# A change to a kernel

A Trainium2 kernel in raw Bass. Each change is traced through the code before it is run; then its result is given, and at the end why.

## The inputs

From the reference program:

~~~python
D_MODEL = 1024
BATCH = 1
SEQ = 1024
DEPTH = 2
ROPE_THETA = 10000.0
NORM_EPS = 1e-6
Q_BLOCK = 128
DIFF_HEADS = 4
DIFF_HEAD_DIM = 64
DIFF_QK_WIDTH = DIFF_HEADS * 2 * DIFF_HEAD_DIM
DIFF_WIDTH = DIFF_HEADS * 2 * DIFF_HEAD_DIM
DIFF_SUBLN_EPS = 1e-5
MLA_HEADS = 4
MLA_NOPE_DIM = 64
MLA_ROPE_DIM = 32
MLA_V_DIM = 64
MLA_Q_RANK = 256
MLA_KV_RANK = 128
MLA_WIDTH = MLA_HEADS * MLA_V_DIM
RET_HEADS = 4
RET_QK_DIM = 64
RET_V_DIM = 64
RET_CHUNK = 128
RET_QK_WIDTH = RET_HEADS * RET_QK_DIM
RET_WIDTH = RET_HEADS * RET_V_DIM
RET_GN_EPS = 1e-6
MIX_WIDTH = DIFF_WIDTH + MLA_WIDTH + RET_WIDTH
IN_SIZES = (DIFF_QK_WIDTH, DIFF_QK_WIDTH, DIFF_WIDTH,
            MLA_Q_RANK, MLA_KV_RANK, MLA_ROPE_DIM,
            RET_QK_WIDTH, RET_QK_WIDTH, RET_WIDTH, RET_WIDTH)
IN_COLS = sum(IN_SIZES)
FFN_HIDDEN = -(-8 * D_MODEL // (3 * 256)) * 256
kernel_name = "hybrid_diff_mla_retention_block"
_drawn_inputs = setup_inputs
def setup_inputs(seed: int = 0) -> dict:
    key = jax.random.key(seed)
    ks = jax.random.split(key, 24)
    f32 = jnp.float32
    L = DEPTH
    def dense(k, shape, fan_in):
        return jax.random.normal(k, shape, f32) * (fan_in ** -0.5)
    def gain(k, shape):
        return 1.0 + 0.01 * jax.random.normal(k, shape, f32)
    x = jax.random.normal(ks[0], (BATCH, SEQ, D_MODEL), f32)
    positions = (jnp.arange(SEQ, dtype=jnp.int32)[None, :]
                 + jax.random.randint(ks[1], (BATCH, 1), 0, 1024, dtype=jnp.int32))
    return {
        "x": x,
        "positions": positions,
        "attn_norm": gain(ks[2], (L, D_MODEL)),
        "w_in": dense(ks[3], (L, D_MODEL, IN_COLS), D_MODEL),
        "diff_lam_q1": 0.1 * jax.random.normal(ks[4], (L, DIFF_HEAD_DIM), f32),
        "diff_lam_k1": 0.1 * jax.random.normal(ks[5], (L, DIFF_HEAD_DIM), f32),
        "diff_lam_q2": 0.1 * jax.random.normal(ks[6], (L, DIFF_HEAD_DIM), f32),
        "diff_lam_k2": 0.1 * jax.random.normal(ks[7], (L, DIFF_HEAD_DIM), f32),
        "diff_subln": gain(ks[8], (L, 2 * DIFF_HEAD_DIM)),
        "mla_q_norm": gain(ks[9], (L, MLA_Q_RANK)),
        "mla_w_uq": dense(ks[10], (L, MLA_Q_RANK, MLA_HEADS * (MLA_NOPE_DIM + MLA_ROPE_DIM)), MLA_Q_RANK),
        "mla_kv_norm": gain(ks[11], (L, MLA_KV_RANK)),
        "mla_w_ukv": dense(ks[12], (L, MLA_KV_RANK, MLA_HEADS * (MLA_NOPE_DIM + MLA_V_DIM)), MLA_KV_RANK),
        "ret_gn_w": gain(ks[13], (L, RET_WIDTH)),
        "ret_gn_b": 0.01 * jax.random.normal(ks[14], (L, RET_WIDTH), f32),
        "w_out": dense(ks[15], (L, MIX_WIDTH, D_MODEL), MIX_WIDTH),
        "ffn_norm": gain(ks[16], (L, D_MODEL)),
        "w_gate": dense(ks[17], (L, D_MODEL, FFN_HIDDEN), D_MODEL),
        "w_up": dense(ks[18], (L, D_MODEL, FFN_HIDDEN), D_MODEL),
        "w_down": dense(ks[19], (L, FFN_HIDDEN, D_MODEL), FFN_HIDDEN),
        "final_norm": gain(ks[20], (D_MODEL,)),
    }
def setup_inputs(seed=0):
    import zlib
    import numpy as np
    out = dict(_drawn_inputs(seed))
    spreads = {}
    factors = {'attn_norm': 3.706,
     'diff_subln': 7.842,
     'mla_q_norm': 8.0,
     'mla_kv_norm': 8.0,
     'ret_gn_w': 8.0,
     'ret_gn_b': 8.0,
     'ffn_norm': 6.233,
     'final_norm': 5.914}
    for name, (base, spread) in spreads.items():
        noise = np.random.default_rng([zlib.crc32(name.encode()), seed]).standard_normal(out[name].shape)
        drawn = base * np.exp(spread * noise) if base else spread * noise
        out[name] = jnp.asarray(drawn.astype(out[name].dtype))
    for name, factor in factors.items():
        out[name] = (out[name] * factor).astype(out[name].dtype)
    return out
~~~

## The kernel

This version passes the check below. Parts that the changes do not touch are left out, as marked.

~~~python
import math
from contextlib import ExitStack
import numpy as np
import concourse.bass as bass
from concourse import mybir
F32 = mybir.dt.float32
F32R = mybir.dt.float32r
I32 = mybir.dt.int32
ALU = mybir.AluOpType
ACT = mybir.ActivationFunctionType
AX_X = mybir.AxisListType.X
P = 128
DEPTH = 2
SEQ = 1024
D = 1024
T = SEQ // P
KD = D // P
DESC = range(T - 1, -1, -1)
DIFF_HEADS, DIFF_DIM = 4, 64
MLA_HEADS, NOPE, ROPE, MLA_V = 4, 64, 32, 64
MLA_QK = NOPE + ROPE
Q_RANK, KV_RANK = 256, 128
RET_HEADS, RET_DIM = 4, 64
RET_PAIRS = RET_HEADS // 2
FFN = 2816
HALF = FFN // 2
PAIRS = HALF // P
KH = KD // 2
DIFF_W = DIFF_HEADS * 2 * DIFF_DIM
RET_W = RET_HEADS * RET_DIM
# ... lines 31 to 35 left out
MIX_RET = DIFF_W + MLA_HEADS * MLA_V
# ... lines 37 to 40 left out
CH_DIFF, CH_MLA, CH_UKV, CH_RET, CH_OUT, CHUNKS = 0, 4, 5, 6, 8, 10
# ... lines 42 to 46 left out
PT_RINGS = sum(groups_of_four(t) for t in range(T))
NORM2_RINGS = 2 * KD + 2
RING = 2 * KD + 4 * (T + PT_RINGS) + (T + 4 * (T + PT_RINGS)) + 2 * T + 2 * KD + NORM2_RINGS
PARTS = 4
# ... lines 51 to 59 left out
    ring, after = 2 * KD, {}
# ... lines 61 to 67 left out
PER = dict(
    params_in=16 * 8, ret_in=16 * 3, x_saved=16, x_back0=16, x_back1=16, mix_in=16,
    w_in0=16 * (3 + 3 + 1 + 4 + 4 + 1), w_in1=16 * (3 + 3 + 4 + 1), w_gain=1, w_hi=PARTS * CHUNKS, w_lo=CHUNKS,
    lam=5, n_sq=2 * T, n_ms=5, n_rstd=5, n_xn=2 * T, tr_done=RING, tr_hi=RING - NORM2_RINGS, tr_free=RING - 1,
# ... lines 72 to 74 left out
    inv_sum=ATT_UNITS, lam_ratio=DIFF_HEADS * T, p_ready=DIFF_HEADS * T, pv_done=ATT_UNITS, o_free=ATT_UNITS,
    o_sq=DIFF_HEADS * T, o_ms=3 * DIFF_HEADS * T, o_rr=DIFF_HEADS * T, o_out=ATT_UNITS,
# ... lines 77 to 85 stand in the diff
    gu=7 * 2 * PAIRS,
    u_s1=2 * PAIRS, u_s2=2 * PAIRS, u_s3=2 * PAIRS, u_g0=2 * PAIRS, u_u1=2 * PAIRS, u_u0=2 * PAIRS, u_c=2 * PAIRS, u_g1=2 * PAIRS,
# ... lines 88 to 128 left out
def hybrid_block_kernel(nc, x, positions, attn_norm, w_in, diff_lam_q1, diff_lam_k1, diff_lam_q2, diff_lam_k2,
# ... lines 130 to 138 left out
    KB = 1024
    HT, WSLOT, XREG, EREG, MREG, CREG = 0, 64 * KB, 128 * KB, 160 * KB, 176 * KB, 200 * KB
    def sb(name, shape, dt, at):
        return nc.alloc_sbuf_tensor_at(name, shape, dt, offset=base + at)
# ... lines 143 to 158 left out
    X = sb("X", [P, T, D], F32, XREG)
    mixed_rows = sb("mixed_rows", [P, T, D], F32, XREG)
# ... lines 161 to 193 left out
    gn_w = sb("gn_w", [P, RET_W], F32, EREG + 2 * KB)
    gn_b = sb("gn_b", [P, RET_W], F32, EREG + 3 * KB)
# ... lines 196 to 199 left out
    rv = [sb(f"rv{i}", [P, 2, 2, RET_DIM], F32R, HT + (22 + i) * KB) for i in range(5)]
    r_z = [sb(f"r_z{n}", [P, 4 * P], F32, slots[1] + (16 + 2 * n) * KB if n < T else
              slots[1] + (12 + 2 * (n - T)) * KB if n < T + 2 else MREG + (2 * (n - T - 3) if n > T + 2 else 10) * KB)
           for n in range(2 * T)]
    r_ab = (sb("r_a", [P, 4, 2, 32], F32, slots[1] + 8 * KB + 512), sb("r_b", [P, 4, 2, 32], F32, slots[1] + 9 * KB + 512))
    r_rot = [z[:, 0:2 * P].rearrange("p (v d) -> p v d", v=4) for z in r_z]
    r_at = sb("r_at", [P, 2 * P], F32, HT + 38 * KB)
# ... lines 207 to 217 stand in the diff
        return (sb(name + "_hi", [P, KH, 512], F32R, at), sb(name + "_lo", [P, KH, 512], F32R, at + 8 * KB),
                sb(name + "_raw", [P, KH, 512], F32, at + 8 * KB))
    ht_hi_raw = sb("ht_hi_raw", [P, KD, SEQ], F32, HT)
    ht_lo_raw = sb("ht_lo_raw", [P, KD, SEQ], F32, HT + 32 * KB)
    h_t2, h_t3, h_t4 = (h_part(f"h_t{i}", HT + (96 + 16 * (i - 2)) * KB) for i in (2, 3, 4))
    first, second = slice(0, 512), slice(512, SEQ)
    low, high = slice(0, KH), slice(KH, KD)
# ... lines 225 to 260 left out
    def keep(name, shape, dt=F32):
        size = -(-4 * int(np.prod(shape[1:])) // 32) * 32
        at[0] += size
        return sb(name, shape, dt, at[0] - size)
    ident = keep("ident", [P, P])
    ident_r = keep("ident_r", [P, P], F32R)
    mask_r = keep("mask_r", [P, P], F32R)
    subln = keep("subln", [P, P])
    cos_d = keep("cos_d", [P, T, 32])
# ... lines 270 to 276 stand in the diff
        taken[0] += size
        cols = stats[:, taken[0] - size:taken[0]]
        if len(shape) == 1:
            return cols
        names = "abc"[:len(shape)]
        return cols.rearrange(f"p ({' '.join(names)}) -> p {' '.join(names)}", **dict(zip(names, shape)))
    xz = small(2, 4)
    cd = small(2)
    lam_const = small(2)
# ... lines 286 to 296 left out
    neg_max = small(2, 2)
    exp_sum = small(2, 2)
    inv_sum = small(4, 2)
    ratio = small(2)
    o_ss = small(2)
    o_ms = small(2)
    o_rs = small(2)
    o_rr = small(2)
    m_ss = small(2, T)
# ... lines 306 to 317 stand in the diff
    ctx = ExitStack()
    with ctx:
        ctx.enter_context(nc.allow_non_contiguous_dma(reason="columns of gains and positions, a few KB"))
        banks = ctx.enter_context(nc.psum_tensor("banks", [P, 8, 512], F32))
        S = {name: ctx.enter_context(nc.semaphore(name)) for name in PER}
# ... lines 323 to 330 left out
        NORM_BANKS = (4, 5, 6, 7)
        RET_INNER, RET_STATE, RET_OUT = (0, 1), 7, (2, 3)
# ... lines 333 to 338 left out
        MLA_UNITS = MLA_HEADS * T
        MLA_STEPS = range(MLA_UNITS + 3)
# ... lines 341 to 346 stand in the diff
            return 0 if chunk == CH_RET + 1 else chunk % 2
        block = ctx.enter_context(nc.Block())
        @block.sync
        def _(sp):
            sp.dma_start(consts[:], const_dram).then_inc(S["const_in"], 16)
            sp.dma_start(ident[:], const_dram[:, C_IDENT:C_IDENT + P]).then_inc(S["const_in"], 16)
            sp.dma_start(xz[:], const_dram[:, C_XZ:C_XZ + 8]).then_inc(S["const_in"], 16)
            sp.dma_start(cd[:], const_dram[:, C_CD:C_CD + 2]).then_inc(S["const_in"], 16)
            sp.dma_start(pos_int[:], positions.rearrange("b (t p) -> p (b t)", p=P)).then_inc(S["pos_in"], 16)
            for half in (1, 0):
                tiles = slice(4 * half, 4 * half + 4)
                sp.dma_start(X[:, tiles, :], x[0].rearrange("(t p) d -> p t d", p=P)[:, tiles, :]).then_inc(S[f"x_in{half}"], 16)
            const2 = const_dram[:, C_LAM:C_LAM + 2 * DEPTH].rearrange("p (l c) -> l p c", l=DEPTH)
            mixed = mixed_dram.rearrange("(t p) d -> t p d", p=P)
            with sp.Fori(0, DEPTH) as L:
# ... lines 362 to 425 left out
                arrives(gn_w[:], ret_gn_w[L].partition_broadcast(P), "ret_in")
                arrives(gn_b[:], ret_gn_b[L].partition_broadcast(P), "ret_in")
# ... lines 428 to 442 stand in the diff
                wuv = w_up[L].rearrange("(k p) n -> p k n", p=P)
                wdv = w_down[L].rearrange("(h k p) (c n) -> h c p k n", h=2, p=P, c=2)
                def load_gu(m, g, name):
                    cols = bass.ds(g * P + m * HALF, P)
                    dst = fw_a21[m][:] if name == "a21" else fw[m][name][2][:]
                    arrives(dst, (wgv if name[1] == "1" else wuv)[:, low if name[2] == "1" else high, cols], f"fw_in{m}")
# ... lines 449 to 460 left out
                sp.wait_ge(S["tr_done"], L * PER["tr_done"] + RING)
# ... lines 462 to 528 left out
        def _(pe):
# ... lines 530 to 540 left out
            with pe.Fori(0, DEPTH) as L:
# ... lines 542 to 552 left out
                def transpose_rows(tiles, ready, count, blocks=range(KD), n=4):
                    pe.wait_ge(S[ready], L * PER[ready] + count)
                    for k in blocks:
                        bank = take_ring(4)
                        for j in range(n):
                            tr = pe.transpose(bank[:, tokens(j)], tiles[:, j, tokens(k)], ident[:])
                        tr.then_inc(S["tr_done"], 1)
# ... lines 560 to 738 left out
                def ret_transpose(p, t):
                    n = p * T + t
                    pe.wait_ge(S["rope_sum"], L * PER["rope_sum"] + ROPE_RET + n + 1)
                    bank = take_ring()
                    pe.transpose(bank[:, tokens(0)], r_rot[n][:, 0:2, :].rearrange("p a d -> p (a d)"), ident[:])
                    pe.transpose(bank[:, tokens(1)], r_rot[n][:, 2:4, :].rearrange("p a d -> p (a d)"), ident[:]).then_inc(S["tr_done"], 1)
                    ret_ready[n] = ring[0]
                ret_ready = {}
                def ret_inner(p, t):
                    n = p * T + t
                    pe.wait_ge(S["tr_free"], L * PER["tr_free"] + ret_ready[n])
                    if n >= 1:
                        pe.wait_ge(S["r_at"], L * PER["r_at"] + n)
                    hi, lo = rt_hi[n % 3], rt_lo[n % 3]
                    for j in range(2):
                        at_ = slice(64 * j, 64 * j + 64)
                        mm = products(banks[:, RET_INNER[j], 0:P], split((hi[at_, 1, :], lo[at_, 1, :]), (hi[at_, 0, :], lo[at_, 0, :])))
                    mm.then_inc(S["ri_done"], 1)
                    if t < T - 1:
                        n_s = p * (T - 1) + t
                        pe.wait_ge(S["r_kzhi"], L * PER["r_kzhi"] + n + 1)
                        pe.wait_ge(S["r_kzlo"], L * PER["r_kzlo"] + n + 1)
                        pe.wait_ge(S["r_vlo"], L * PER["r_vlo"] + n + 1)
                        if n_s >= 1:
                            pe.wait_ge(S["r_st"], L * PER["r_st"] + n_s)
                        products(banks[:, RET_STATE, 0:P], split((rk_hi[n % 2][:], rk_lo[n % 2][:]), (rv[n % 5][:, :, 0, :], rv[n % 5][:, :, 1, :])))\
                            .then_inc(S["rs_done"], 1)
                def ret_output(p, t):
                    n = p * T + t
                    pe.wait_ge(S["r_athi"], L * PER["r_athi"] + n + 1)
                    pe.wait_ge(S["r_atlo"], L * PER["r_atlo"] + n + 1)
                    pe.wait_ge(S["r_vlo"], L * PER["r_vlo"] + n + 1)
                    if n >= 1:
                        pe.wait_ge(S["r_take"], L * PER["r_take"] + n)
# ... lines 773 to 775 left out
                    for j in range(2):
# ... lines 777 to 780 left out
                        for i, (hi, lo, sides) in enumerate(operands):
                            pe.matmul(banks[:, RET_OUT[j], 0:P].rearrange("p (c d) -> p c d", c=2), hi, sides, start=i == 0, stop=False)
                            mm = pe.matmul(banks[:, RET_OUT[j], 0:64], lo, sides[:, 0, :], start=False, stop=i == len(operands) - 1)
# ... lines 784 to 801 stand in the diff
                    pe.wait_ge(S["w_hi"], L * PER["w_hi"] + CH_OUT + c + 1)
                    pe.wait_ge(S["w_lo"], L * PER["w_lo"] + CH_OUT + c + 1)
                    for t in range(T):
# ... lines 805 to 807 left out
                        pairs = [pair for k in range(KD) for pair in
# ... lines 809 to 812 left out
                def transpose_last_tile():
                    pe.wait_ge(S["n_xn"], L * PER["n_xn"] + 2 * T)
                    for c in range(2):
# ... lines 816 to 818 left out
                        tr.then_inc(S["tr_done"], 1)
                    assert ring[0] == RING
                def gate_up(g, has_before):
                    for m in range(2):
                        order = gu_order(not has_before and m == 0)
                        for i, p in enumerate(order):
# ... lines 825 to 846 left out
                            if not has_before and m == 1 and p == 1:
                                pe.wait_ge(S["tr_free"], L * PER["tr_free"] + RING - 1)
# ... lines 849 to 857 left out
                for i in range(DN_STEPS):
                    p, k = DN_ORDER[i // PAIRS], i % PAIRS
                    pe.wait_ge(S["db_lo"], L * PER["db_lo"] + i + 1)
                    if k == 0:
# ... lines 862 to 867 left out
                        else:
                            taken = {2: "d_s1", 7: "d_s2", 5: "d_x11", 4: "d_s3", 3: "d_x22"}[p]
# ... lines 870 to 877 left out
        def _(act):
# ... lines 879 to 885 left out
            with act.Fori(0, DEPTH) as L:
# ... lines 887 to 901 left out
                def high_rows(half, gain, blocks=range(KD)):
                    for k in blocks:
                        r = round_ring()
                        act.activation(ht_hi[:, k, tokens(4 * half, 4)], banks[:, NORM_BANKS[r % 4], :], ACT.Copy,
                                       scale=gain[:, k:k + 1] if gain is not None else 1.0).then_inc(S["tr_hi"], 1)
                def weights(chunk, parts=range(PARTS)):
                    if chunk < CH_MLA:
                        w, n = w_diff[chunk % 2], 3 * (chunk // 2 + 1)
                    elif chunk == CH_MLA:
                        w, n = w_mla, 7
                    elif chunk == CH_UKV:
                        act.wait_ge(S["w_gain"], L * PER["w_gain"] + 1)
                        return round_weights(chunk, 16 * 10, [(w_uq[0][:], w_uq[2][:]), (w_ukv[0][:], w_ukv[2][:])], 2)
                    elif chunk < CH_OUT:
                        w, n = w_ret, (11, 15)[chunk % 2]
                    else:
                        w, n = w_o[chunk % 2], (16, 11)[chunk % 2]
                    step = KD // PARTS
                    round_weights(chunk, 16 * n, [(w[0][:, i * step:(i + 1) * step, :], w[2][:, i * step:(i + 1) * step, :])
                                                  for i in parts])
# ... lines 922 to 1023 left out
                def mla_qk(u):
# ... lines 1025 to 1027 left out
                    act.activation(mq_hi[:, tokens(t)], bank[:, 0:P], ACT.Copy, scale=MLA_SCALE)
                    act.activation(mk_hi[:, tokens(t)], bank[:, P:2 * P], ACT.Copy).then_inc(S["tr_hi"], 1)
                for u in range(3, T + 4):
                    if u <= T:
                        mla_high(u - 1)
                    if u < T + 2:
                        mla_up(u - 2)
# ... lines 1035 to 1047 stand in the diff
                        act.wait_ge(S["ri_done"], L * PER["ri_done"] + n - 1)
                        if rs_count(n - 1):
                            act.wait_ge(S["rs_done"], L * PER["rs_done"] + rs_count(n - 1))
                    act.activation(rk_hi[n % 2][:], r_rot[n][:, 2:4, :].rearrange("p a d -> p (a d)"), ACT.Copy)\
                        .then_inc(S["r_kzhi"], 1)
                def rs_count(n):
                    return n - n // T
                def ret_high(n):
                    r = round_ring()
                    if n >= 3:
                        act.wait_ge(S["ro_done"], L * PER["ro_done"] + n - 2)
                    act.activation(rt_hi[n % 3][:].rearrange("p b n -> p (b n)"), banks[:, TR_BANKS[r % 2], 0:2 * P], ACT.Copy)\
                        .then_inc(S["tr_hi"], 1)
                def ret_inner(n):
                    act.wait_ge(S["r_at"], L * PER["r_at"] + n + 1)
                    if n >= 2:
                        act.wait_ge(S["ro_done"], L * PER["ro_done"] + n - 1)
                    act.activation(r_at_hi[n % 2][:], r_at[:], ACT.Copy).then_inc(S["r_athi"], 1)
                    if n % T < T - 1:
                        i = rs_count(n)
# ... lines 1068 to 1080 stand in the diff
                        high_probs(DIFF_UNITS + a - 1, tile_of(a - 1), mpt_hi[(a - 1) % 2], 1)
                    if 0 <= a < MLA_UNITS:
                        exponentials(2 * DIFF_UNITS + a, mexpo[a % 2][:, 0:(tile_of(a) + 1) * P], a, 0, tile_of(a))
                    if a in ret_unit_at:
                        n = ret_unit_at[a]
                        act.wait_ge(S["z_done"], L * PER["z_done"] + Z_RET + n + 1)
                        act.activation(r_z[n][:], banks[:, Z_BANK, :], ACT.Copy).then_inc(S["z_free"], 1)
                    if a + T < MLA_UNITS:
                        mla_qk(a + T)
                    for p in range(RET_PAIRS):
                        if 0 <= a - ROUND_RET[p] < PARTS:
                            weights(CH_RET + p, [a - ROUND_RET[p]])
# ... lines 1093 to 1113 stand in the diff
                        if i < 3:
                            act.wait_ge(S[f"fw_in{m}"], L * PER[f"fw_in{m}"] + g * 64 + 64)
# ... lines 1116 to 1118 left out
                def evict_rows(dst, blocks, n=512):
                    for k in blocks:
                        r = round_ring()
                        st = act.activation(dst[:, k % KH, 0:n], banks[:, NORM_BANKS[r % 4], 0:n], ACT.Copy, scale=ffn_gain[:, k:k + 1])
                        st.then_inc(S["tr_free"], 1)
                def h_high(p, src, cols=slice(0, 512)):
                    act.activation(HX[p][0][:, :, cols], src[:, :, cols], ACT.Copy).then_inc(S["h_hi"], 1)
                gu_high(0, 0, HI_ORDER)
                for t in range(T):
                    square_rows(1, t, t, "out_add", T + t + 1)
                    if t == T - 3:
                        act.wait_ge(S["x_kept0"], L * PER["x_kept0"] + PER["x_kept0"])
                        evict_rows(f11, range(KH))
                        act.wait_ge(S["tr_free"], L * PER["tr_free"] + RING - NORM2_RINGS + KH)
                        h_high(1, f11[:])
                    if t == T - 2:
                        evict_rows(f21, range(KH, KD))
                        act.wait_ge(S["tr_free"], L * PER["tr_free"] + RING - NORM2_RINGS + 2 * KH)
                        h_high(2, f21[:])
                def evict_last_tile():
                    evict_rows(HX[3][2], range(KH, KD), 3 * P)
                    r = round_ring()
                    for k in range(KH):
                        st = act.activation(f12[:, k, late], banks[:, NORM_BANKS[r % 4], tokens(k)], ACT.Copy, scale=ffn_gain[:, k:k + 1])
                    st.then_inc(S["h_f32"], 1)
# ... lines 1144 to 1147 left out
                    act.wait_ge(S["tr_free"], L * PER["tr_free"] + RING - 1)
# ... lines 1149 to 1228 left out
        def _(dve):
# ... lines 1230 to 1256 left out
            with dve.Fori(0, DEPTH) as L:
# ... lines 1258 to 1267 left out
                def low_rows(half, gain, blocks=range(KD)):
                    for k in blocks:
                        r = low_ring()
                        at_ = tokens(4 * half, 4)
                        bank = banks[:, NORM_BANKS[r % 4], :]
                        hi = ht_hi[:, k, at_].bitcast(F32)
                        if gain is None:
                            lo = dve.tensor_tensor(ht_lo[:, k, at_], bank, hi, ALU.subtract)
                        else:
                            lo = dve.scalar_tensor_tensor(ht_lo[:, k, at_], bank, gain[:, k:k + 1], hi, ALU.mult, ALU.subtract)
                        lo.then_inc(S["tr_free"], 1)
# ... lines 1279 to 1431 left out
                def ret_rotate(n):
# ... lines 1433 to 1437 left out
                    rotate(r_z[n][:, 0:2 * P], r_ab[0], r_ab[1], n % T).then_inc(S["rope_ab"], 1)
                def ret_low_v(n):
                    dve.wait_ge(S["v_hi"], L * PER["v_hi"] + ROPE_RET + n + 1)
                    dve.tensor_tensor(rv[n % 5][:, :, 1, :], r_z[n][:, 2 * P:3 * P].rearrange("p (j d) -> p j d", j=2),
                                      rv[n % 5][:, :, 0, :].bitcast(F32), ALU.subtract).then_inc(S["r_vlo"], 1)
                def rs_count(n):
                    return n - n // T
                def ret_low(n):
                    r = low_ring()
                    dve.tensor_tensor(rt_lo[n % 3][:].rearrange("p b n -> p (b n)"), banks[:, TR_BANKS[r % 2], 0:2 * P],
                                      rt_hi[n % 3][:].rearrange("p b n -> p (b n)").bitcast(F32), ALU.subtract).then_inc(S["tr_free"], 1)
                def ret_inner(n):
# ... lines 1450 to 1452 left out
                    dve.wait_ge(S["ri_done"], L * PER["ri_done"] + n + 1)
                    if n >= 1:
                        dve.wait_ge(S["r_atlo"], L * PER["r_atlo"] + n)
                    dve.tensor_tensor(r_at[:].rearrange("p (j n) -> p j n", j=2), banks[:, 0:2, 0:P], causal[:].unsqueeze(1).to_broadcast([P, 2, P]), ALU.mult).then_inc(S["r_at"], 1)
                    if n % T < T - 1:
# ... lines 1458 to 1462 left out
                        if n % T == 0:
                            st = dve.tensor_copy(r_st[:], banks[:, RET_STATE, 0:P])
# ... lines 1465 to 1485 stand in the diff
                    if n % T < T - 1:
                        i = rs_count(n)
# ... lines 1488 to 1498 stand in the diff
                    if a < MLA_UNITS and a % T:
# ... lines 1500 to 1507 left out
                    if a - 1 in ret_unit_at:
# ... lines 1509 to 1527 stand in the diff
                        dve.wait_ge(S["gu"], L * PER["gu"] + g * 14 + (7 * m - 7))
                    a11, a12, a22, s1, s2, s3, s4 = (fw[m][n][2][:] for n in ("a11", "a12", "a22", "s1", "s2", "s3", "s4"))
                    done = L * PER["f_sum"] + g * 8 + 4 * m
                    dve.tensor_tensor(s1, fw_a21[m][:], a22, ALU.add).then_inc(S["f_sum"], 1)
# ... lines 1532 to 1535 left out
                    dve.tensor_tensor(s4, a12, s2, ALU.subtract).then_inc(S["f_sum"], 1)
                def h_low(p, src, n, cols=slice(0, 512)):
# ... lines 1538 to 1545 stand in the diff
                    if q % 4 == 0 and q < T:
                        dve.wait_ge(S[f"x_back{q // 4}"], L * PER[f"x_back{q // 4}"] + 16)
                    dve.wait_ge(S["out_done"], L * PER["out_done"] + q + 1)
                    dve.tensor_tensor(X[:, t, cols], X[:, t, cols], banks[:, q % 4, :], ALU.add).then_inc(S["out_add"], 1)
# ... lines 1550 to 1561 left out
                def h_sum(n, dst, a, b, cols=slice(0, 512)):
                    if n > 1:
                        dve.wait_ge(S["h_sum"], L * PER["h_sum"] + n - 1)
                    dve.tensor_tensor(dst[:, :, cols], a[:, :, cols], b[:, :, cols], ALU.subtract).then_inc(S["h_sum"], 1)
                def sums_of_halves():
                    dve.wait_ge(S["tr_free"], L * PER["tr_free"] + RING - 2 - KH)
                    h_sum(1, t1, f12, f11, early)
                    dve.wait_ge(S["tr_free"], L * PER["tr_free"] + RING - 2)
                    dve.wait_ge(S["tr_done"], L * PER["tr_done"] + RING)
                    h_sum(2, t2_raw, f22, t1, early)
                    for k in range(KH):
                        st = dve.tensor_scalar(f22[:, k, late], banks[:, NORM_BANKS[(RING - 1) % 4], tokens(k)], ffn_gain[:, KH + k:KH + k + 1],
                                               None, ALU.mult)
                    st.then_inc(S["tr_free"], 1)
                    dve.wait_ge(S["h_f32"], L * PER["h_f32"] + 1)
                    h_sum(3, t1, f12, f11, late)
                    dve.wait_ge(S["tr_free"], L * PER["tr_free"] + RING - 1)
# ... lines 1579 to 1710 left out
        def _(pool):
# ... lines 1712 to 1715 left out
            with pool.Fori(0, DEPTH) as L:
                def inverse_roots(norm, groups, done):
                    squared = norm * T
                    for i, (start, end) in enumerate(groups):
                        cols = slice(start, end)
# ... lines 1721 to 1728 left out
                def weights(chunk, parts=range(PARTS)):
                    if chunk == CH_UKV:
                        pool.wait_ge(S["w_hi"], L * PER["w_hi"] + PARTS * (chunk + 1))
                        pool.tensor_tensor(w_uq[1][:], w_uq[2][:], w_uq[0][:].bitcast(F32), ALU.subtract)
                        pool.tensor_tensor(w_ukv[1][:], w_ukv[2][:], w_ukv[0][:].bitcast(F32), ALU.subtract).then_inc(S["w_lo"], 1)
                        return
                    w = (w_diff[chunk % 2] if chunk < CH_MLA else w_mla if chunk == CH_MLA else
                         w_ret if chunk < CH_OUT else w_o[chunk % 2])
                    step = KD // PARTS
                    for i in parts:
                        pool.wait_ge(S["w_hi"], L * PER["w_hi"] + PARTS * chunk + i + 1)
                        k = slice(i * step, (i + 1) * step)
                        st = pool.tensor_tensor(w[1][:, k, :], w[2][:, k, :], w[0][:, k, :].bitcast(F32), ALU.subtract)
                        if i == PARTS - 1:
                            st.then_inc(S["w_lo"], 1)
# ... lines 1744 to 1781 left out
                def mla_k_rotation(units, kab):
# ... lines 1783 to 1785 left out
                    pool.tensor_tensor(m_k[:, units, :, NOPE:], a, b, ALU.add).then_inc(S["m_krope"], 1)
                def mla_q_rotation(t):
                    u = T - 1 - t
                    pool.wait_ge(S["m_qab"], L * PER["m_qab"] + u + 1)
                    pool.tensor_tensor(m_q[:, t, :, NOPE:], mq_a[:].rearrange("p h s d -> p h (s d)"), mq_b[:].rearrange("p h s d -> p h (s d)"),
                                       ALU.add).then_inc(S["m_qrope"], 1)
# ... lines 1792 to 1821 left out
                for step in range(MLA_UNITS + 3):
# ... lines 1823 to 1829 left out
                    if step - 1 in ret_unit_at:
                        n = ret_unit_at[step - 1]
                        pool.wait_ge(S["rope_ab"], L * PER["rope_ab"] + ROPE_RET + n + 1)
                        pool.tensor_tensor(r_rot[n], r_ab[0][:].rearrange("p v s d -> p v (s d)"),
                                           r_ab[1][:].rearrange("p v s d -> p v (s d)"), ALU.add).then_inc(S["rope_sum"], 1)
                    for p in range(RET_PAIRS):
                        if 0 <= step - ROUND_RET[p] < PARTS:
                            weights(CH_RET + p, [step - ROUND_RET[p]])
                def rs_count(n):
                    return n - n // T
                def ret_low_k(n):
                    b = n % 2
                    pool.wait_ge(S["r_kzhi"], L * PER["r_kzhi"] + n + 1)
                    pool.tensor_tensor(rk_lo[b][:], r_rot[n][:, 2:4, :].rearrange("p a d -> p (a d)"), rk_hi[b][:].bitcast(F32), ALU.subtract)\
                        .then_inc(S["r_kzlo"], 1)
# ... lines 1845 to 1880 stand in the diff
                    for p in gu_order(first):
                        name = GU_WEIGHT[p]
# ... lines 1883 to 1891 left out
                def add_down(p):
                    taken = {6: "d_s2", 7: "d_s3"}[p]
                    if p == 6:
                        pool.wait_ge(S["x_again"], L * PER["x_again"] + PER["x_again"])
                    for j in range(4):
                        pool.wait_ge(S[taken], L * PER[taken] + j + 1)
                        if p == 6:
                            pool.tensor_tensor(X[:, j, 512:D], X[:, j, 512:D], d_s2[:, j, :], ALU.add).then_inc(S["d_x12"], 1)
                        else:
                            for cols in (slice(0, 512), slice(512, D)):
                                pool.tensor_tensor(X[:, 4 + j, cols], X[:, 4 + j, cols], d_s1[:, j, :], ALU.add).then_inc(S["d_x2"], 1)
# ... lines 1903 to 1905 left out
            for i, t in enumerate(NORM_TILES):
                col = slice(t, t + 1)
                pool.wait_ge(S["f_sq"], i + 1)
                pool.tensor_scalar(row_ms[:, col], row_ss[:, col], 1.0 / D, NORM_EPS, ALU.mult, ALU.add).then_inc(S["f_ms"], 1)
# ... lines 1910 to 1937 left out
~~~

## The check

Each version is built for the chip and then run in the instruction-level simulator with its race detector on. The run must end, and the outputs must be finite and agree with the reference within bounds. A version can fail by a data race, a semaphore race, a deadlock, NaN or inf, wrong values, a read of memory that it has not written, or a refusal by the build. The simulator fills memory that was never written with NaN and refuses most reads of bytes that still belong to an earlier tile.

## Change 1, to the kernel above

~~~diff
--- before.py
+++ after.py
@@ -77,9 +77,9 @@
     mix_out0=8 * ATT_UNITS, mix_out1=8 * ATT_UNITS,
     m_sq=T, m_sq2=T, m_ms=2, m_rstd=2, m_kab=2, m_krope=3, u_done=T, m_nope=T, m_vhi=T, m_qab=T, u_free=T,
     m_qrope=T, m_cn=T,
-    r_vlo=2 * T, r_take=2 * T, r_nb=2 * T, r_kzhi=2 * T, r_kzlo=2 * T, ri_done=2 * T, r_at=2 * T, r_athi=2 * T, r_atlo=2 * T,
+    r_vlo=2 * T, r_take=2 * T, r_nb=T, r_gate=2 * T, r_kzhi=2 * T, r_kzlo=2 * T, ri_done=2 * T, r_at=2 * T, r_athi=2 * T, r_atlo=2 * T,
     ro_done=2 * T, rs_done=2 * (T - 1), r_st=2 * (T - 1), r_sthi=2 * (T - 1), r_stlo=2 * (T - 1),
-    r_bn=2 * T, r_mv=2 * T, r_ms=2 * T, r_rstd=2 * T, r_on=2 * T, r_gw=2 * T, r_gb=2 * T, r_mx=2 * T,
+    r_bn=2 * T, r_mv=2 * T, r_ms=T, r_rstd=T, r_on=2 * T, r_gw=T, r_gb=T, r_mx=T,
     out_done=2 * T, out_add=2 * T,
     x_kept0=16 * 4, x_kept1=16 * 4, h_f32=1, h_hi=9, h_sum=7, h_lo=9,
     fw_in0=16 * 4 * PAIRS, fw_in1=16 * 4 * PAIRS, f_sum=4 * 2 * PAIRS, f_hi=7 * 2 * PAIRS, f_lo=7 * 2 * PAIRS,
@@ -207,11 +207,9 @@
     r_at_hi = [sb(f"r_at_hi{i}", [P, 2 * P], F32R, HT + (8 + i) * KB) for i in range(2)]
     r_at_lo = [sb(f"r_at_lo{i}", [P, 2 * P], F32R, HT + (10 + i) * KB) for i in range(2)]
     r_st = sb("r_st", [P, P], F32, MREG + 13 * KB)
-    r_sum = [sb(f"r_sum{i}", [P, 2, RET_DIM], F32, MREG + 13 * KB + 512 + 512 * i) for i in range(2)]
+    r_sum = [sb(f"r_sum{i}", [P, 2, 2, RET_DIM], F32, HT + (35 + i) * KB) for i in range(3)]
     r_st2 = [sb(f"r_st2{i}", [P, 2, P], F32R, HT + (27 + i) * KB) for i in range(3)]
-    r_gate = [sb(f"r_gate{i}", [P, P], F32, MREG + 17 * KB + 512 * i) for i in range(6)]
-    r_norm = [sb(f"r_norm{i}", [P, P], F32, MREG + 20 * KB + 512 * i) for i in range(2)]
-    r_mx = [sb(f"r_mx{i}", [P, P], F32, MREG + 21 * KB + 512 * i) for i in range(2)]
+    r_norm = [sb(f"r_norm{i}", [P, 2, P], F32, MREG + (17 + i) * KB) for i in range(2)]
     rows, rows1 = sb("rows", [P, 4, D], F32, MREG), sb("rows1", [P, 4, D], F32, EREG)
     row_square = sb("row_square", [P, D], F32, MREG + 16 * KB)
     def h_part(name, at):
@@ -270,7 +268,7 @@
     sin_d = keep("sin_d", [P, T, 2, 32])
     cos_m = keep("cos_m", [P, T, 16])
     sin_m = keep("sin_m", [P, T, 2, 16])
-    stats = keep("stats", [P, 188])
+    stats = keep("stats", [P, 208])
     taken = [0]
     def small(*shape):
         size = int(np.prod(shape))
@@ -306,12 +304,12 @@
     m_msq = small(2, T)
     m_rs = small(2, T)
     bn = small(2, 2, 6)
-    mv = small(2, 2, 2)
-    r_rs = small(2, 2)
-    r_ms = small(2, 2)
-    r_nb = small(2, 2)
+    mv = small(2, 4, 2)
+    r_rs = small(2, 4)
+    r_ms = small(2, 4)
+    r_nb = small(2, 4)
     minus_half = small(4)
-    assert taken[0] <= 188, taken[0]
+    assert taken[0] <= 208, taken[0]
     assert base + at[0] <= nc.sbuf_usable_end, at[0] - CREG
     lam_vec = sb("lam_vec", [P, 4, DIFF_DIM], F32, MREG + 20 * KB)
     lam_prod = sb("lam_prod", [P, DIFF_DIM], F32, MREG + 21 * KB)
@@ -341,6 +339,8 @@
         RET_UNITS = RET_PAIRS * T
         ret_unit_at = {(7 if n < T else 13) + n: n for n in range(RET_UNITS)}
         ROUND_RET = (0, 17)
+        RET_STEPS = range(RET_UNITS + 8)
+        ROUND_OUT = {4: 0, 7: 1, 10: 2, 13: 3}
         FINAL_POOL = 4
         NORM_TILES = (4, 5, 6, 7, 0, 1, 2, 3)
         def slot(chunk):
@@ -428,15 +428,13 @@
                 sp.wait_ge(S["mix_out0"], L * PER["mix_out0"] + PER["mix_out0"])
                 sp.wait_ge(S["mix_out1"], L * PER["mix_out1"] + PER["mix_out1"])
                 arrives(mixed_rows[:, :, 0:MIX_RET], mixed_dram.rearrange("(t p) d -> p t d", p=P)[:, :, 0:MIX_RET], "mix_in")
-                sp.wait_ge(S["r_kzlo"], L * PER["r_kzlo"] + T + 2)
-                sp.wait_ge(S["r_vlo"], L * PER["r_vlo"] + T + 2)
+                sp.wait_ge(S["r_mx"], L * PER["r_mx"] + T // 2 + 1)
                 sp.sem_inc(S["passed"], 1)
-                sp.wait_ge(S["tr_done"], L * PER["tr_done"] + RING - 2 * 2 * KD - RET_UNITS + T + 2)
                 load_out(1)
                 sp.wait_ge(S["x_saved"], L * PER["x_saved"] + 16)
                 sp.sem_inc(S["passed"], 1)
                 for half in range(2):
-                    sp.wait_ge(S["tr_done"], L * PER["tr_done"] + RING - NORM2_RINGS - 2 * KD + (half + 1) * KD)
+                    sp.wait_ge(S["tr_done"], L * PER["tr_done"] + RING - NORM2_RINGS - 2 + 2 * half)
                     arrives(X[:, 4 * half:4 * half + 4, :], x_dram.rearrange("(t p) d -> p t d", p=P)[:, 4 * half:4 * half + 4, :],
                             f"x_back{half}")
                 wgv = w_gate[L].rearrange("(k p) n -> p k n", p=P)
@@ -784,18 +782,21 @@
                     mm.then_inc(S["ro_done"], 1)
                 pe.wait_ge(S["s_exp"], L * PER["s_exp"] + PER["s_exp"])
                 pe.wait_ge(S["o_free"], L * PER["o_free"] + PER["o_free"])
-                for n in range(1, RET_UNITS + 3):
-                    if n <= RET_UNITS:
-                        ret_transpose((n - 1) // T, (n - 1) % T)
-                    if 2 <= n < RET_UNITS + 2:
-                        ret_inner((n - 2) // T, (n - 2) % T)
-                    if n >= 3:
-                        ret_output((n - 3) // T, (n - 3) % T)
+                for u in RET_STEPS:
+                    if u < RET_UNITS:
+                        ret_transpose(u // T, u % T)
+                    if 0 <= u - 1 < RET_UNITS:
+                        ret_inner((u - 1) // T, (u - 1) % T)
+                    if 0 <= u - 2 < RET_UNITS:
+                        ret_output((u - 2) // T, (u - 2) % T)
                 pe.wait_ge(S["z_free"], L * PER["z_free"] + Z_UNITS)
                 ring_empty()
                 pe.wait_ge(S["mix_in"], L * PER["mix_in"] + 16)
-                transpose_rows(mixed_rows[:, 0:4, :], "r_mx", T + 4)
-                transpose_rows(mixed_rows[:, 4:8, :], "r_mx", 2 * T)
+                for blocks in (range(KD - 2), range(KD - 2, KD)):
+                    for half in range(2):
+                        if blocks[0]:
+                            pe.wait_ge(S["r_mx"], L * PER["r_mx"] + T // 2 + 2 * half + 2)
+                        transpose_rows(mixed_rows[:, 4 * half:4 * half + 4, :], "mix_in", 16, blocks)
                 ring_empty()
                 pe.wait_ge(S["r_take"], L * PER["r_take"] + 2 * T)
                 for c in range(2):
@@ -1035,13 +1036,11 @@
                     if u >= 4:
                         mla_qk(u - 4)
                 def ret_gate_and_v(n):
-                    if n >= 6:
-                        act.wait_ge(S["r_mx"], L * PER["r_mx"] + n - 5)
                     if n >= 5:
                         act.wait_ge(S["ro_done"], L * PER["ro_done"] + n - 4)
                     act.wait_ge(S["rope_ab"], L * PER["rope_ab"] + ROPE_RET + n + 1)
                     act.activation(rv[n % 5][:, :, 0, :], r_z[n][:, 2 * P:3 * P].rearrange("p (j d) -> p j d", j=2), ACT.Copy).then_inc(S["v_hi"], 1)
-                    act.activation(r_gate[n % 6][:], r_z[n][:, 3 * P:4 * P], ACT.Silu)
+                    act.activation(r_z[n][:, 3 * P:4 * P], r_z[n][:, 3 * P:4 * P], ACT.Silu).then_inc(S["r_gate"], 1)
                 def ret_high_k(n):
                     act.wait_ge(S["rope_sum"], L * PER["rope_sum"] + ROPE_RET + n + 1)
                     if n >= 2:
@@ -1068,13 +1067,14 @@
                         act.wait_ge(S["r_st"], L * PER["r_st"] + i + 1)
                         act.activation(r_st2[i % 3][:, 0, :], r_st[:], ACT.Copy, scale=cd[:, n // T:n // T + 1]).then_inc(S["r_sthi"], 1)
                 def ret_normed(n):
-                    b = n % 2
-                    act.wait_ge(S["r_nb"], L * PER["r_nb"] + n + 1)
-                    if n >= 2:
-                        act.wait_ge(S["r_gw"], L * PER["r_gw"] + n - 1)
+                    m, i = n // 2, n % 2
+                    b = m % 2
+                    act.wait_ge(S["r_nb"], L * PER["r_nb"] + m + 1)
+                    if m >= 2:
+                        act.wait_ge(S["r_mx"], L * PER["r_mx"] + m - 1)
                     for j in range(2):
-                        st = act.activation(r_norm[b][:, 64 * j:64 * j + 64], r_sum[b][:, j, :], ACT.Identity,
-                                            bias=r_nb[:, b, j:j + 1], scale=r_rs[:, b, j:j + 1])
+                        st = act.activation(r_norm[b][:, i, 64 * j:64 * j + 64], r_sum[m % 3][:, i, j, :], ACT.Identity,
+                                            bias=r_nb[:, b, 2 * i + j:2 * i + j + 1], scale=r_rs[:, b, 2 * i + j:2 * i + j + 1])
                     st.then_inc(S["r_on"], 1)
                 for a in MLA_STEPS:
                     if 0 <= a - 1 < MLA_UNITS:
@@ -1093,21 +1093,22 @@
                     if a > MLA_UNITS:
                         n = a - MLA_UNITS - 1
                         ret_gate_and_v(n)
-                for n in range(1, RET_UNITS + 4):
-                    if 1 <= n <= RET_UNITS:
-                        ret_high(n - 1)
-                        ret_high_k(n - 1)
-                    if 2 <= n < RET_UNITS + 2:
-                        ret_inner(n - 2)
-                    if n >= 4:
-                        ret_normed(n - 4)
-                    if n + 1 < RET_UNITS:
-                        ret_gate_and_v(n + 1)
-                    if 2 <= n < 2 + PARTS:
-                        weights(CH_OUT, [n - 2])
+                for u in RET_STEPS:
+                    if u < RET_UNITS:
+                        ret_high(u)
+                        ret_high_k(u)
+                    if u + 2 < RET_UNITS:
+                        ret_gate_and_v(u + 2)
+                    if 0 <= u - 7 < RET_UNITS:
+                        ret_normed(u - 7)
+                    if 0 <= u - 1 < RET_UNITS:
+                        ret_inner(u - 1)
+                    if u in ROUND_OUT:
+                        weights(CH_OUT, [ROUND_OUT[u]])
                 weights(CH_OUT + 1)
-                high_rows(0, None)
-                high_rows(1, None)
+                for blocks in (range(KD - 2), range(KD - 2, KD)):
+                    for half in range(2):
+                        high_rows(half, None, blocks)
                 def gu_high(m, g, names):
                     for name in names:
                         i = HI_ORDER.index(name)
@@ -1465,21 +1466,23 @@
                         else:
                             st = dve.scalar_tensor_tensor(r_st[:], r_st[:], cd[:, p:p + 1], banks[:, RET_STATE, 0:P], ALU.mult, ALU.add)
                         st.then_inc(S["r_st"], 1)
+                def ret_take(n):
+                    m, i = n // 2, n % 2
+                    dve.wait_ge(S["ro_done"], L * PER["ro_done"] + n + 1)
+                    if m >= 3:
+                        dve.wait_ge(S["r_on"], L * PER["r_on"] + 2 * (m - 2))
+                    dve.tensor_reduce(r_sum[m % 3][:, i], banks[:, RET_OUT[0]:RET_OUT[1] + 1, 0:P].rearrange("p j (c d) -> p j d c", c=2),
+                                      AX_X, ALU.add).then_inc(S["r_take"], 1)
                 def ret_moments(n):
-                    b = n % 2
-                    dve.wait_ge(S["ro_done"], L * PER["ro_done"] + n + 1)
-                    if n >= 2:
-                        dve.wait_ge(S["r_on"], L * PER["r_on"] + n - 1)
-                    dve.tensor_reduce(r_sum[b][:], banks[:, RET_OUT[0]:RET_OUT[1] + 1, 0:P].rearrange("p j (c d) -> p j d c", c=2),
-                                      AX_X, ALU.add).then_inc(S["r_take"], 1)
+                    m, i = n // 2, n % 2
                     dve.wait_ge(S["r_take"], L * PER["r_take"] + n + 1)
                     for j in range(2):
-                        st = dve.bn_stats(bn[:, b, j, :], r_sum[b][:, j, :])
+                        st = dve.bn_stats(bn[:, i, j, :], r_sum[m % 3][:, i, j, :])
                     st.then_inc(S["r_bn"], 1)
                     dve.wait_ge(S["r_bn"], L * PER["r_bn"] + n + 1)
                     dve.sem_inc(S["passed"], 1)
                     for j in range(2):
-                        st = dve.bn_aggr(mv[:, b, j, :], bn[:, b, j, :])
+                        st = dve.bn_aggr(mv[:, m % 2, 2 * i + j, :], bn[:, i, j, :])
                     st.then_inc(S["r_mv"], 1)
                 def ret_state_low(n):
                     p = n // T
@@ -1488,11 +1491,11 @@
                         dve.wait_ge(S["r_sthi"], L * PER["r_sthi"] + i + 1)
                         dve.scalar_tensor_tensor(r_st2[i % 3][:, 1, :], r_st[:], cd[:, p:p + 1], r_st2[i % 3][:, 0, :].bitcast(F32),
                                                  ALU.mult, ALU.subtract).then_inc(S["r_stlo"], 1)
-                def ret_offset(n):
-                    b = n % 2
-                    dve.wait_ge(S["r_rstd"], L * PER["r_rstd"] + n + 1)
-                    if n >= 2:
-                        dve.wait_ge(S["r_on"], L * PER["r_on"] + n - 1)
+                def ret_offset(m):
+                    b = m % 2
+                    dve.wait_ge(S["r_rstd"], L * PER["r_rstd"] + m + 1)
+                    if m >= 2:
+                        dve.wait_ge(S["r_on"], L * PER["r_on"] + 2 * (m - 1))
                     dve.scalar_tensor_tensor(r_nb[:, b, :], mv[:, b, :, 0], -1.0, r_rs[:, b, :], ALU.mult, ALU.mult).then_inc(S["r_nb"], 1)
                 for a in MLA_STEPS:
                     mla_take(a - 3)
@@ -1509,19 +1512,21 @@
                         ret_rotate(ret_unit_at[a - 1])
                     if a > MLA_UNITS:
                         ret_low_v(a - MLA_UNITS - 1)
-                for n in range(1, RET_UNITS + 4):
-                    if 1 <= n <= RET_UNITS:
-                        ret_low(n - 1)
-                    if 2 <= n < RET_UNITS + 2:
-                        ret_inner(n - 2)
-                    if n >= 4:
-                        ret_offset(n - 4)
-                    if n + 1 < RET_UNITS:
-                        ret_low_v(n + 1)
-                    if 2 <= n < RET_UNITS + 2:
-                        ret_state_low(n - 2)
-                    if 3 <= n < RET_UNITS + 3:
-                        ret_moments(n - 3)
+                for u in RET_STEPS:
+                    if 0 <= u - 3 < RET_UNITS:
+                        ret_take(u - 3)
+                    if u < RET_UNITS:
+                        ret_low(u)
+                    if 0 <= u - 1 < RET_UNITS:
+                        ret_inner(u - 1)
+                    if 0 <= u - 3 < RET_UNITS:
+                        ret_moments(u - 3)
+                    if u >= 6 and u % 2 == 0 and u // 2 - 3 < RET_UNITS // 2:
+                        ret_offset(u // 2 - 3)
+                    if u + 2 < RET_UNITS:
+                        ret_low_v(u + 2)
+                    if 0 <= u - 1 < RET_UNITS:
+                        ret_state_low(u - 1)
                 def gu_sums(m, g, has_before):
                     dve.wait_ge(S[f"fw_in{m}"], L * PER[f"fw_in{m}"] + g * 64 + 64)
                     if has_before and not (m == 1 and isinstance(g, int) and g == 0):
@@ -1538,8 +1543,9 @@
                     dve.wait_ge(S["h_hi"], L * PER["h_hi"] + n)
                     dve.tensor_tensor(HX[p][1][:, :, cols], src[:, :, cols], HX[p][0][:, :, cols].bitcast(F32), ALU.subtract)\
                         .then_inc(S["h_lo"], 1)
-                for half in range(2):
-                    low_rows(half, None)
+                for blocks in (range(KD - 2), range(KD - 2, KD)):
+                    for half in range(2):
+                        low_rows(half, None, blocks)
                 for q in range(2 * T):
                     c, t = q // T, q % T
                     cols = slice(c * 512, (c + 1) * 512)
@@ -1845,36 +1851,44 @@
                 def ret_inner(n):
                     pool.wait_ge(S["r_athi"], L * PER["r_athi"] + n + 1)
                     pool.tensor_tensor(r_at_lo[n % 2][:], r_at[:], r_at_hi[n % 2][:].bitcast(F32), ALU.subtract).then_inc(S["r_atlo"], 1)
-                def ret_root(n):
-                    b = n % 2
-                    pool.wait_ge(S["r_mv"], L * PER["r_mv"] + n + 1)
+                def ret_root(m):
+                    b, p = m % 2, 2 * m // T
+                    pool.wait_ge(S["r_mv"], L * PER["r_mv"] + 2 * m + 2)
+                    if m >= 2:
+                        pool.wait_ge(S["r_on"], L * PER["r_on"] + 2 * (m - 1))
                     pool.sem_inc(S["passed"], 1)
-                    pool.tensor_tensor(r_ms[:, b, :], mv[:, b, :, 1], xz[:, n // T, 2:4], ALU.add).then_inc(S["r_ms"], 1)
-                    pool.wait_ge(S["r_ms"], L * PER["r_ms"] + n + 1)
+                    pool.tensor_tensor(r_ms[:, b, :].rearrange("p (i j) -> p i j", i=2), mv[:, b, :, 1].rearrange("p (i j) -> p i j", i=2),
+                                       xz[:, p, 2:4].unsqueeze(1).to_broadcast([P, 2, 2]), ALU.add).then_inc(S["r_ms"], 1)
+                    pool.wait_ge(S["r_ms"], L * PER["r_ms"] + m + 1)
                     inverse_root(r_rs[:, b, :], r_ms[:, b, :]).then_inc(S["r_rstd"], 1)
-                def ret_finish(n):
-                    b, p = n % 2, n // T
-                    pool.wait_ge(S["r_on"], L * PER["r_on"] + n + 1)
+                def ret_finish(m):
+                    b, p = m % 2, 2 * m // T
+                    pool.wait_ge(S["r_on"], L * PER["r_on"] + 2 * m + 2)
                     cols = slice(p * P, (p + 1) * P)
-                    if n == 0:
+                    w, bias = (x[:, cols].unsqueeze(1).to_broadcast([P, 2, P]) for x in (gn_w, gn_b))
+                    if m == 0:
                         pool.wait_ge(S["ret_in"], L * PER["ret_in"] + PER["ret_in"])
-                    pool.tensor_tensor(r_mx[b][:], r_norm[b][:], gn_w[:, cols], ALU.mult).then_inc(S["r_gw"], 1)
-                    pool.wait_ge(S["r_gw"], L * PER["r_gw"] + n + 1)
-                    pool.tensor_tensor(r_mx[b][:], r_mx[b][:], gn_b[:, cols], ALU.add).then_inc(S["r_gb"], 1)
-                    pool.wait_ge(S["r_gb"], L * PER["r_gb"] + n + 1)
-                    pool.tensor_tensor(mixed_rows[:, n % T, MIX_RET + p * P:MIX_RET + (p + 1) * P], r_mx[b][:], r_gate[n % 6][:], ALU.mult)\
-                        .then_inc(S["r_mx"], 1)
-                for n in range(RET_UNITS + 4):
-                    if 1 <= n <= RET_UNITS:
-                        ret_low_k(n - 1)
-                    if 2 <= n < RET_UNITS + 2:
-                        ret_inner(n - 2)
-                    if n >= 4:
-                        ret_finish(n - 4)
-                    if 3 <= n < RET_UNITS + 3:
-                        ret_root(n - 3)
-                    if 2 <= n < 2 + PARTS:
-                        weights(CH_OUT, [n - 2])
+                    pool.tensor_tensor(r_norm[b][:], r_norm[b][:], w, ALU.mult).then_inc(S["r_gw"], 1)
+                    pool.wait_ge(S["r_gw"], L * PER["r_gw"] + m + 1)
+                    pool.tensor_tensor(r_norm[b][:], r_norm[b][:], bias, ALU.add).then_inc(S["r_gb"], 1)
+                    pool.wait_ge(S["r_gate"], L * PER["r_gate"] + 2 * m + 2)
+                    pool.wait_ge(S["r_gb"], L * PER["r_gb"] + m + 1)
+                    for i in range(2):
+                        n = 2 * m + i
+                        st = pool.tensor_tensor(mixed_rows[:, n % T, MIX_RET + p * P:MIX_RET + (p + 1) * P], r_norm[b][:, i, :],
+                                                r_z[n][:, 3 * P:4 * P], ALU.mult)
+                    st.then_inc(S["r_mx"], 1)
+                for u in RET_STEPS:
+                    if u < RET_UNITS:
+                        ret_low_k(u)
+                    if 0 <= u - 1 < RET_UNITS:
+                        ret_inner(u - 1)
+                    if u >= 5 and u % 2 == 1 and (u - 5) // 2 < RET_UNITS // 2:
+                        ret_root((u - 5) // 2)
+                    if u >= 9 and u % 2 == 1:
+                        ret_finish((u - 9) // 2)
+                    if u in ROUND_OUT:
+                        weights(CH_OUT, [ROUND_OUT[u]])
                 weights(CH_OUT + 1)
                 def gu_low(m, g, first):
                     pool.wait_ge(S["f_sum"], L * PER["f_sum"] + g * 8 + (4 * m + 4))
~~~

### Trace

1. Hunks in order.
   - PER: `r_gate=2 * T` is new; `r_nb`, `r_ms`, `r_rstd`, `r_gw`, `r_gb`, `r_mx` drop to T.
   - Buffers: `r_sum` becomes three 1 KB tiles at HT+35..38 KB; `r_norm` two 1 KB tiles at MREG+17..19 KB; the `r_gate` and `r_mx` tiles go.
   - `stats` grows from 188 to 208; `mv`, `r_rs`, `r_ms`, `r_nb` hold four columns per slot.
   - `RET_STEPS` is range(24); `ROUND_OUT` spreads the output-weight rounding.
   - SP: `load_out(1)` waits `r_mx` 5; the `x_back` counts change.
   - PE: same unit order; the mixed rows are transposed in two passes, blocks 0..5 then 6..7.
   - ACT: in-place Silu into `r_z`, normed at u-7, `high_rows` by pass.
   - DVE: `ret_take` split from `ret_moments`, offset per pair of units, `low_rows` by pass.
   - Pool: root and finish per pair of units, finish working inside `r_norm`.

2. Counts. RET_UNITS is 16, so m runs 0..7. Root runs at odd u=5..19, offset at even u=6..20, finish at odd u=9..23: eight increments each. Take and moments run at u=3..18, normed at u=7..22: sixteen each. Gates are 0 and 1 at a=33, 34 of `MLA_STEPS`, then u+2 for u=0..13: sixteen. Every PER entry agrees.

3. Space. The four widened stats add 8+4+4+4=20, which is 208. In bytes, the printed `keep` calls are 4*512 + 1024 + 2048 + 512 + 1024 + 832 = 7488, against 7424 before (752 rounds to 768). If they start at CREG with base 0, 200 KB + 7488 = 212288, under the roughly 208 KB = 212992 that the Trainium skill's SBUF page gives. The initial `at` and base are left out; growth is 64 bytes.

4. Does `r_sum` meet a neighbour? It ends at HT+38 KB where `r_at` begins; `r_st2` ends at HT+30 and `rv` lies at 22..27. Declarations of `rt_*` and `rk_*` are left out; their 8 KB cannot be placed. The projection operand `ht_lo` there is finished before the first take, because `ro_done` is an increment on a PE matmul issued after the projections that read it. Later `ht_lo` covers HT+32..64 KB: DVE writes it only after `tr_hi` from ACT's `high_rows`, which follows `ret_normed(15)`, the last foreign reader.

5. `r_norm` takes bytes that `r_gate` held. Is `r_z[10]` underneath? The expression gives it MREG+10 KB, and units 11..15 MREG+0..10 KB. No overlap. `row_square`, at MREG+16 KB, is next written after `out_add`, which follows the transposes and all `r_mx`.

6. The in-place Silu overwrites columns 384..511 of `r_z[n]`. Rotation uses columns 0..255 and V uses 256..383. The `rope_ab` wait precedes it. Pool reads after `r_gate >= 2m+2`, both units of the pair. The operands coincide exactly on one ACT instruction, so each element is read at the place it is written.

7. Gates now live longer: does `load_out(1)` overwrite them? Slot 1 holds `r_z[0..9]`. SP waits `r_mx >= 5`, so m=0..4, exactly units 0..9. Removed waits were `r_kzlo`, `r_vlo` and `tr_done` for those units. `r_mx` 5 needs `r_on` 10, hence `r_nb` 5, `r_mv` 10, and DVE's moments of unit 9 at u=12, after its `ret_low_v(9)` at u=7. PE's transposes precede `ro_done` of unit 9, and Pool's `ret_low_k(9)` and `rope_sum` instructions precede the finish on its queue. All removed orderings are implied.

8. Buffer reuse, traced for m=2 (units 4, 5). Take(4) at u=7 uses `r_sum[2]`, fresh; m=3 waits `r_on` 2, which ends group 0. Root(2) waits `r_on` 2, so `r_rs` slot 0 is no longer read by normed 0 and 1. Offset(2) has the same wait for `r_nb`. Normed(4) waits `r_mx` 1, finish of m=0, before reusing `r_norm[0]`.
   `mv` has no wait of its own: moments(4) at u=7 overwrites the slot of m=0. Offset(0) ran on DVE at u=6 after `r_rstd` 1, ahead of take(4), so the `r_take` 5 wait of moments(4) covers its read, and Pool's read precedes the `r_rstd` increment. Closed. The two `bn` slots are read by DVE's own earlier `bn_aggr`, and each new `bn_stats` is ahead of its aggregate by `r_bn`.

9. Does the rotation of steps close a wait cycle? At a middle step u=9:
   - PE transposes 9, needing `ret_low(7)`; inner 8 needs low(8), r_at(7); output 7 needs ACT and Pool inner(7) and take(6), which is first in DVE step 9 and needs output 6 from PE step 8.
   - ACT high(9) needs transpose 9 and output 6. Normed(2), m=1, needs offset(1), DVE step 8. Inner(8) needs DVE inner(8), which needs PE inner 8.
   - DVE offset(2) at step 10 needs root(2) at Pool step 9, which needs moments(5) at DVE step 8 and normed(1) at ACT step 8.
   - Pool finish(0) needs normed(1), ACT step 8. The `ret_in` wait stays there, at m=0.
   First trips: take(0) at u=3 follows output 0 at PE step 2. Last: root(7) at 19 needs moments(15) at 18; offset 20, normed 15 at 22, finish(7) at 23. Every edge goes to an earlier step or forward in the same one. `weights(CH_OUT+1)` needs `load_out(1)`, released by finish(4) at Pool step 17, before that engine's loop ends. No cycle.

10. Mixed rows. MIX_RET is 512+256=768, six blocks of 128. The first pass reads only columns loaded by `mix_in`. The second reads block 6 (pair 0) and 7 (pair 1): half 0 waits `r_mx` 4+0+2=6, units 0..11, hence pair-1 tiles 0..3; half 1 waits 8. Ring counts: 12, then 2, then 2, total 16. Half 0 is fully read at 14, matching `RING - NORM2_RINGS - 2`; half 1 at 16, matching `+ 2 * half`. ACT and DVE loops use the same blocks/half/k nesting, so the ring slots line up. Could the output products read a half early by the old count? PE's `ring_empty()` stands before them.

11. The first pass may start before the finishes end. Does it hurt PSUM or HT? Banks 4..7 are reused, bank 7 having held the state. PE's last `ret_output` waits `r_athi` 16, which follows `r_at` 16 on DVE, queued after the last state read. Banks 2 and 3 are guarded by `r_take >= 2T` before the output products. Pool's remaining finishes touch MREG, EREG, slot 1 before its load, and other columns of `mixed_rows`, none of `ht_hi` or `ht_lo`.

12. Operand forms. `xz[:, p, 2:4].unsqueeze(1)` broadcasts to [P,2,2]; `mv[:, b, :, 1]` splits into i and j with column 2i+j, as normed's bias and scale use. `gn_w` broadcasts over two units. Pool works only in SBUF. Does the body of `inverse_root` accept four columns? It is left out; `minus_half` has four columns. The two final products carry one increment on the second; each Pool core does its share of the first before the second, as the Trainium skill's GPSIMD page describes, so that increment covers both.

13. No fault follows from the printed lines. The riskiest access is Pool's late read of `r_z[n][:, 3P:4P]` in slot 1, closed by SP's `r_mx` wait of `T // 2 + 1`. Residual risk is the unprinted placement of `rt_*`/`rk_*` and the body of `inverse_root`. The forecast is a pass.

Verdict before the run: it passes the check (chance of passing: 84 in 100).

### Result

The version passed the check. It also gave the right result on a Trainium2 chip.

## Why change 1 passed

A near version failed with a data race:

~~~text
RaceCondition: Single-core race (core 0)
WRITE(r_norm1_221) without proper synchronization with prior op WRITE(r_norm1_221) which is Activation instruction #646, but this WRITE is only synchronized with Activation instructions through #639.
Prior Instruction I-11656 : ACT Activation wait:S[r_mx]>=R[Activation_tmp_9166] out=[dt.float32@r_norm1_221_set+128:[[256, 128], [1, 64]]] in=[dt.float32@r_sum1_215_set+128:[[256, 128], [1, 64]], dt.float32@stats_299_set+196:[[208, 128], [1, 1]], dt.float32@stats_299_set+180:[[208, 128], [1, 1]], 0] func=ActivationFunctionType.Identity 
[cut]
~~~

From that version to this one:

~~~diff
--- before.py
+++ after.py
@@ -1106,5 +1106,4 @@
                     if u in ROUND_OUT:
                         weights(CH_OUT, [ROUND_OUT[u]])
-                ret_normed(RET_UNITS - 1)
                 weights(CH_OUT + 1)
                 for blocks in (range(KD - 2), range(KD - 2, KD)):
@@ -1523,5 +1522,5 @@
                     if 0 <= u - 3 < RET_UNITS:
                         ret_moments(u - 3)
-                    if u >= 6 and u % 2 == 0:
+                    if u >= 6 and u % 2 == 0 and u // 2 - 3 < RET_UNITS // 2:
                         ret_offset(u // 2 - 3)
                     if u + 2 < RET_UNITS:
~~~

The delicate place is the handover of `r_norm` from ACT to Pool. `ret_finish` now multiplies and adds inside `r_norm[b]`, so ACT must write each unit exactly once before it. `if 0 <= u - 7 < RET_UNITS:` runs at u=7..22, sixteen calls, each adding one to `r_on`. `ret_finish(7)` waits for `r_on` 16, so both units of the last pair are then written. Earlier reuse of a slot is held by ACT's `r_mx` wait for `m - 1`.

The near version had `ret_normed(RET_UNITS - 1)` once more after that loop: a seventeenth call, which writes unit 15 a second time. Its message fits: the prior write is `r_norm1` at +128, read from `r_sum1` at +128, which is m=7, i=1, j=0, with a wait on `r_mx`. The other write was synchronized with ACT only through #639, not #646. It is ACT's own repeated write: the repeat's waits, `r_nb` 8 and `r_mx` 6, reach back only to `r_on` 12, which is #639, the last write of unit 11, so nothing orders the repeated write after the first. The message does not name that engine.

The repeat's own wait, `r_mx` 6, covers the slot's previous pair, m=5, and not m=7. The rule, an order between two writes of the same bytes, comes from the message; the counts come from the code.

The trace in hindsight. The forecast was right. Step 2 decided it, counting sixteen normed calls at u=7..22, with step 8 on reuse of `r_norm` and step 9 placing normed 15 at u=22 and finish(7) at u=23. Step 13 named the late read of `r_z` in slot 1 as riskiest; its closing by `r_mx` 5 holds, while the near run shows a second write of `r_norm` on ACT as a place that does break. Left-out lines carried steps 3, 4 and 12: the start of the constant region, the placement of `rt_*` and `rk_*`, and the body of `inverse_root`. The passing build and simulator run settle these for the checker; the chip run separately gave the right result.

To carry over. When a consumer starts working in place on a producer's buffer and the software pipeline is restaggered, count the producer's calls over the loop and any tail call, and check that the consumer's last semaphore count is met only by the final write of that buffer.
